# A change to a kernel

A Trainium2 kernel in raw Bass. Each change is traced through the code before it is run; then its result is given, and at the end why.

## The inputs

From the reference program:

~~~python
D_MODEL = 1024
BATCH = 1
SEQ = 512
DEPTH = 1
N_Q_HEADS = 16
N_KV_HEADS = 2
HEAD_DIM = 64
Q_GROUP = N_Q_HEADS // N_KV_HEADS
WINDOW = 128
BLOCK = 128
ATTN_W = N_Q_HEADS * HEAD_DIM
KV_W = N_KV_HEADS * HEAD_DIM
N_BUCKETS = 32
MAX_DISTANCE = 128
LRU_W = D_MODEL
LRU_BLOCKS = 8
LRU_BW = LRU_W // LRU_BLOCKS
CONV_W = 4
LRU_C = 8.0
N_EXPERTS = 16
N_GROUPS = 4
EXPERTS_PER_GROUP = N_EXPERTS // N_GROUPS
TOP_K = 2
EXPERT_FF = 512
ALPHA = (2 * DEPTH) ** 0.25
BETA = (8 * DEPTH) ** -0.25
LN_EPS = 1e-5
IN_SPLITS = (ATTN_W, KV_W, KV_W, LRU_W, LRU_W, D_MODEL, D_MODEL)
IN_W = sum(IN_SPLITS)
kernel_name = "hybrid_swa_rglru_grouped_moe_deepnorm_adaln"
~~~

The reference program's inputs, by name, type and shape:

~~~text
x: float32 [1, 512, 1024]
c: float32 [1, 1024]
ada_w: float32 [1, 1024, 6144]
ada_b: float32 [1, 6144]
w_in: float32 [1, 1024, 5376]
attn_sink: float32 [1, 16]
rel_bias: float32 [32, 16]
conv_w: float32 [1, 4, 1024]
conv_b: float32 [1, 1024]
lru_wa: float32 [1, 8, 128, 128]
lru_ba: float32 [1, 1024]
lru_wx: float32 [1, 8, 128, 128]
lru_bx: float32 [1, 1024]
lru_lambda: float32 [1, 1024]
w_out: float32 [1, 1024, 1024]
ln1_g: float32 [1, 1024]
ln1_b: float32 [1, 1024]
router_w: float32 [1024, 16]
router_b: float32 [16]
moe_w_gate: float32 [1, 16, 1024, 512]
moe_w_up: float32 [1, 16, 1024, 512]
moe_w_down: float32 [1, 16, 512, 1024]
ln2_g: float32 [1, 1024]
ln2_b: float32 [1, 1024]
~~~

## The kernel

This version passes the check below. Parts that the changes do not touch are left out, as marked.

~~~python
import math
from contextlib import ExitStack
import numpy as np
import concourse.bass as bass
from concourse import mybir
ALU = mybir.AluOpType
ACT = mybir.ActivationFunctionType
AX = mybir.AxisListType
F32 = mybir.dt.float32
F32R = mybir.dt.float32r
BF16 = mybir.dt.bfloat16
I32 = mybir.dt.int32
U32 = mybir.dt.uint32
P = 128
D = 1024
KT = D // P
T = 512
NT = T // P
NQ, HD = 16, 64
WIN = 128
NBUCKET, MAXDIST = 32, 128
NE, GRP, EPG = 16, 4, 4
FF = 512
FT = FF // P
ALPHA = 2 ** 0.25
EPS = 1e-5
LRU_C = 8.0
MASKED = -1e30
COL_Q, COL_K, COL_V, COL_LX = 0, 1024, 1152, 1280
COL_LG, COL_GA, COL_GB = 2304, 3328, 4352
TILES = ([("k", 0, COL_K), ("v", 0, COL_V)]
# ... lines 32 to 34 left out
         + [("gb", i, COL_GB + P * i) for i in range(KT)]
         + [("ga", i, COL_GA + P * i) for i in range(KT)])
NPROJ = len(TILES)
AT = {(kind, i): s for s, (kind, i, _) in enumerate(TILES)}
NSLOT = NPROJ + 1
SPLITS = ([[s + 2] for s in range(39)] + [[41, 42], [43, 44], [45, 46], [47, 48], [49]])
OUT_ORDER = [(t, k) for t in range(2) for k in range(KT)] + [(2, 0), (3, 0), (2, 1), (3, 1)] + [(t, k) for t in (2, 3) for k in range(2, KT)]
NU = 16
START = [13 + (3 * n) // 2 for n in range(NU)]
UNIT_AT = {s: n for n, s in enumerate(START)}
NA2 = 16
A2_BUFS = 3
A2_AT = [3 + (10 * n) // NA2 for n in range(NA2)]
SUB = 32
NOVER = 31
NBLK = NE + NOVER
TCOL = NBLK + 5
ZERO_ROW = (NBLK + 3) * SUB
NSLOTS = 3
ZERO_FROM = list(range(NE, NBLK + 4, 4))
ZERO_AT = 20
C_ID, C_LOW, C_HOT, C_TOK, C_EXP, C_LT, C_GT, C_COLG, C_SEL, C_END = 0, 128, 256, 640, 644, 660, 676, 692, 693, 709
C_IOTA, C_ROW, C_FLIP, C_SEQ = C_END, C_END + 64, C_END + 64 + P, C_END + 64 + 2 * P
FIRST, MORE, LAST, NUM, ORDER = 0, NE, 2 * NE, 3 * NE, 3 * NE + 1
NCTRL = ORDER + NE
NFREE = NE - 3
def constants():
    c = np.zeros((P, C_END + 64 + 3 * P), np.float32)
    c[:, C_ID:C_ID + P] = np.eye(P)
    c[:, C_LOW:C_LOW + P] = np.triu(np.ones((P, P)), 1)
    dist = np.arange(383) - 127
    exact = NBUCKET // 2
    d = np.maximum(dist, 0)
    df = np.maximum(d, 1).astype(np.float32)
    large = exact + (np.log(df / exact) / math.log(MAXDIST / exact) * (NBUCKET - exact)).astype(np.int32)
    bucket = np.where(d < exact, d, np.minimum(large, NBUCKET - 1))
    for j in range(383):
        if 0 <= dist[j] < WIN:
            c[bucket[j], C_HOT + j] = 1.0
        else:
            c[NBUCKET, C_HOT + j] = MASKED
    c[NBUCKET, C_HOT + 383] = MASKED
    c[:, C_TOK:C_TOK + NT] = np.arange(P)[:, None] + P * np.arange(NT)[None]
    c[:, C_EXP:C_EXP + NE] = np.arange(NE)
    i, j = np.arange(4)[:, None], np.arange(4)[None]
    c[:, C_LT:C_LT + 16] = np.where(i < j, 0.0, np.where(i > j, np.finfo(np.float32).tiny, 3e38)).ravel()
    c[:, C_SEL:C_SEL + NE] = np.arange(P)[:, None] % 32 == np.arange(NE)[None]
    c[:, C_COLG] = np.arange(P) // SUB
    c[:, C_IOTA:C_IOTA + 64] = np.arange(64)
    c[:, C_FLIP:C_FLIP + P] = np.eye(P)[::-1]
    c[:, C_SEQ:C_SEQ + P] = np.arange(P)
    c[:, C_ROW:C_ROW + P] = np.arange(P) % SUB
    return c
def hybrid_layer(nc, x, c, ada_w, ada_b, w_in, attn_sink, rel_bias, conv_w, conv_b, lru_wa, lru_ba,
                 lru_wx, lru_bx, lru_lambda, w_out, ln1_g, ln1_b, router_w, router_b, moe_w_gate,
                 moe_w_up, moe_w_down, ln2_g, ln2_b, consts, out):
    def dram(name, shape, dt=F32):
        return nc.dram_tensor(name, shape, dt, kind="Internal").ap()
    bias_vec_d = dram("bias_vec_d", [NQ, 384])
    mod_d = dram("mod_d", [2, 4, 512])
    u2_d = dram("u2_d", [T, D])
    y_d = dram("y_d", [(NBLK + 4) * SUB, D])
    ctx = ExitStack()
    with ctx:
        base = 16512
        top = [base]
        def region(nbytes):
            at = top[0]
            top[0] += nbytes
            assert top[0] <= 229344, top[0]
            return at
        def at(offset, name, shape, dt=F32):
            size = 4 * int(np.prod(shape[1:]))
            assert offset + size <= 229344, name
            return nc.alloc_sbuf_tensor_at(name, shape, dt, offset=offset), offset + size
        KB = 1024
        R_S = region(5 * KB + 768)
        R_A = region(16 * KB)
        R_B = region(16 * KB)
        R_W = region(36 * KB)
        R_Q = region(16 * KB)
        R_U = region(32 * KB)
        R_Y = region(16 * KB)
        R_Z = region(32 * KB)
        R_T = region(38 * KB)
        def small(name, shape, dt=F32):
            t, end = at(small.at, name, shape, dt)
            small.at = (end + 31) // 32 * 32
            assert small.at <= R_A
            return t
        small.at = R_S
        cst = small("cst", [P, C_END])
        ident = cst[:, C_ID:C_ID + P]
        ones = small("ones", [P, P])
        pcol = small("pcol", [P, 64])
# ... lines 130 to 144 left out
        epst = small("epst", [P, 1])
        yrow = small("yrow", [P, 2, NT], U32)
        idn = [small(f"idn{i}", [P, 1], U32) for i in range(2)]
        x_sb, _ = at(R_A, "x_sb", [P, NT, D])
        uT, _ = at(R_B, "uT", [P, KT, T])
# ... lines 150 to 221 left out
        def route(name, shape, dt=F32):
            t, route.at = at(route.at, name, shape, dt)
            route.at = (route.at + 31) // 32 * 32
            return t
        route.at = R_A
# ... lines 227 to 232 left out
        rank = route("rank", [P, NT * GRP, EPG])
        sel = route("sel", [P, NT * GRP, EPG])
        gsc = route("gsc", [P, NT, GRP])
        grank = route("grank", [P, NT, GRP])
# ... lines 237 to 258 left out
        at_pos = route("at_pos", [P, 2, NT, P], F32R)
        at_blk = route("at_blk", [P, 2, NT, TCOL], F32R)
        at_w = route("at_w", [P, 2, NT, TCOL])
        wtok = route("wtok", [P, 2, NT])
        assert route.at <= R_A + 16 * KB, route.at - R_A
        wgu, wdn = [], []
        for i, homes in enumerate(((R_Q, R_U + 16 * KB, R_Y), (R_Z, R_Z + 16 * KB, R_T), (R_B, R_W, R_W + 16 * KB))):
            wgu.append([at(homes[m], f"w{'gu'[m]}{i}", [P, KT, FF])[0] for m in range(2)])
            wdn.append(at(homes[2], f"wd{i}", [P, FT, D])[0])
        assert R_Z + 32 * KB == R_T and R_B + 16 * KB == R_W
        wg_first = wgu[0][0]
        wgu[0][0] = at(R_A, "wg0_later", [P, KT, FF])[0]
        o = R_T + 16 * KB
        xring = []
        for i in range(2):
            t_, o = at(o, f"xring{i}", [P, 256])
            xring.append(t_)
        xs, o = at(o, "xs", [P, KT, SUB])
        hsil, o = at(o, "hsil", [P, 256])
        h_sb, o = at(o, "h_sb", [P, FF // 4])
        hT, o = at(o, "hT", [P, FT, SUB])
        ysb = [at(R_W + 32 * KB + KB * i, f"ysb{i}", [P, 256])[0] for i in range(4)]
        gate2c, o = at(o, "gate2c", [P, 256])
        wcol, o = at(o, "wcol", [P, 64])
        g1r, o = at(o, "g1r", [P, D])
        b1r, o = at(o, "b1r", [P, D])
        idx, o = at(o, "idx", [P, TCOL], U32)
        o = (o + 31) // 32 * 32
        ctrl, o = at(o, "ctrl", [P, NCTRL], I32)
        assert o <= R_T + 38 * KB
        o = (o + 31) // 32 * 32
        tokf, o = at(o, "tokf", [P, TCOL])
        o = (o + 31) // 32 * 32
        iota_tok, o = at(o, "iota_tok", [P, P])
        scat = []
        for i in range(NT - 1):
            t_, o = at(o, f"scat{i}", [P, 4, P])
            scat.append(t_)
        assert o <= R_T + 38 * KB
        scat.append(at(R_T + 16 * KB, "scat_last", [P, 4, P])[0])
        g2r, be2r = g1r, b1r
        fsum = small("fsum", [P, NT, 3])
        fin = [[at(home + 4 * KB * i, f"fin{i}{j}", [P, D])[0] for j, home in enumerate((R_B, R_Z, R_Q))]
               for i in range(NT)]
        psum = ctx.enter_context(nc.psum_tensor("psum", [P, 8, 512], F32))
        bank = [psum[:, i, :] for i in range(8)]
        scores = psum[:, 2:4, :].rearrange("p a (b s) -> p a b s", b=2)
        ptps = psum[:, 4:6, :].rearrange("p a (b h q) -> p a b h q", b=2, h=2)
        XB = (1, 2, 3, 5)
        def late_rows(t):
            b = 4 - 4 * (t % 2)
            return psum[:, b:b + 4, 256 * (t // 2):256 * (t // 2) + 256]
        def sem(name):
            return ctx.enter_context(nc.semaphore(name))
# ... lines 313 to 318 left out
        dn_in = [sem(f"dn_in{i}") for i in range(NSLOTS)]
        gath = [sem(f"gath{i}") for i in range(2)]
        iota_in = sem("iota_in")
        bias_dma, bias_in0, bias_in1, flip_in = sem("bias_dma"), sem("bias_in0"), sem("bias_in1"), sem("flip_in")
# ... lines 323 to 330 left out
        names = """setup_done pcol_ps bvec_ps xT_ps u_even u_odd mod1_ps mod1_sb u_hi u_lo split_hi split_lo proj_ps evac
            pcol_sb exp_small dve_order c_done bvec_sb conv_done lr_ps li_ps er_done ti_done
            ix_done ta_done m2_done sqrt_done h_done sc_ps mod1_row logit_done exp_done pt_ps pt_sb o_ps pn_done
            ya_done sq_done g_arg g_tanh gelu_done yb_done y_done y_hi y_lo ada2_used
            mod2_raw mod2_row wout_ps wo_used ln_sqrt_in ln_sqrt x1_done u2_done u2T_ps u2T_sb part_ps part_sb logits_ps
            rt_exp_in rt_exp m_done pos_ps ctrl_done pool_went pe_went y_zero z_done idx_ready onehots idx_ps slotw wcol_ps
            fin_z fin_s fin_sqrt xs_rdy gu_ps silu_done h_done_m
            hT_sb d_ps y_ev fin_n fin_out v_ps v_sb idn_done pool_in t_done a2_done route_done exp_table pr_done pos_made x1_sum x1_mean
            scat_done scat_ps""".split()
        S = {n: sem(n) for n in names}
# ... lines 341 to 348 left out
        def load_gate_up(sp, e, slot, half):
            ks = slice(4 * half, 4 * half + 4)
            for m, v in enumerate((wg_v, wu_v)):
                sp.dma_start(wgu[slot][m][:, ks, :], v[e][:, ks, :]).then_inc(gu_in[slot][half], 16)
        def load_down(sp, e, slot):
            for half in range(2):
                sp.dma_start(wdn[slot][:, 2 * half:2 * half + 2, :], wd_v[e][:, half, :, :]).then_inc(dn_in[slot], 16)
        @block.sync
        def _(sp):
# ... lines 358 to 360 left out
            def load_x(q):
                sp.dma_start(x_sb[:, :, 512 * q:512 * q + 512], x_v[:, :, 512 * q:512 * q + 512]).then_inc(x_in[q], 16)
            def load_tile(t):
                if t >= 3:
                    sp.wait_ge(S["split_lo"], t - 2)
                if t < NPROJ:
                    col = TILES[t][2]
                    sp.dma_start(raw[t % 3][:, :].rearrange("p (k n) -> p k n", k=KT),
                                 w_in_v[:, :, col:col + P]).then_inc(raw_in[t % 3], 16)
                else:
                    k = t - NPROJ
                    sp.dma_start(raw[t % 3][:, :], w_out[0, k * P:(k + 1) * P, :]).then_inc(raw_in[t % 3], 16)
# ... lines 373 to 380 left out
            def load_bias(hg):
                if hg >= 2:
                    sp.wait_ge(S["logit_done"], 4 * (hg - 1))
                for par in range(2):
                    src = bass.AP(bias_vec_d.tensor, (4 * hg + par) * 384, [[1, P], [2 * 384, 2], [1, 256]])
                    sp.dma_start(bias[hg % 2][:, par, :, :], src).then_inc(bias_in[hg % 2], 16)
            sp.wait_ge(S["mod1_ps"], 8)
            sp.dma_start(wax[:, 0, :, :], lru_wa[0].rearrange("h i j -> i h j")).then_inc(lruw_in, 16)
# ... lines 389 to 407 left out
            def row_of(i):
                return mod_flat[i * D:(i + 1) * D].partition_broadcast(P)
# ... lines 410 to 423 left out
            def piece(e, slot, m, half):
                ks = slice(4 * half, 4 * half + 4)
                sp.dma_start(wgu[slot][m][:, ks, :], (wg_v, wu_v)[m][e][:, ks, :]).then_inc(gu_in[slot][half], 16)
            for m in range(2):
                for half in range(2):
                    sp.wait_ge(S["wo_used"], 2 * m + half + 1)
                    piece(1, 1, m, half)
            for half in range(2):
                sp.wait_ge(S["wo_used"], 5 + half)
                sp.dma_start(wdn[1][:, 2 * half:2 * half + 2, :], wd_v[1][:, half, :, :]).then_inc(dn_in[1], 16)
            sp.wait_ge(S["wo_used"], KT)
            sp.dma_start(iota[:, :], consts[:, C_IOTA:C_IOTA + 64 + P]).then_inc(iota_in, 16)
            for g in range(4):
                sp.dma_start(gate2c[32 * g:32 * g + 32, :],
                             mod_flat[2 * D + 256 * g:2 * D + 256 * g + 256].partition_broadcast(32)).then_inc(ln1_in, 16)
            sp.dma_start(iota_tok[:, :], consts[:, C_SEQ:C_SEQ + P]).then_inc(ln1_in, 16)
            for half in range(2):
                piece(2, 2, 0, half)
# ... lines 442 to 454 left out
            def expert_at(i):
                return sp.value_load(ctrl[0:1, i], min_val=3, max_val=NE - 1)
# ... lines 457 to 461 left out
            def last_block(i):
                return sp.value_load(ctrl[0:1, i], min_val=0, max_val=NBLK - 1)
            def refill(e, slot, last):
                sp.wait_ge(S["gu_ps"], last + 1)
                for half in range(2):
                    if slot > 0:
                        piece(e, slot, 0, half)
                    piece(e, slot, 1, half)
                sp.wait_ge(S["d_ps"], last + 1)
                load_down(sp, e, slot)
            with sp.Fori(1, 5) as trip:
                for slot in range(NSLOTS):
                    e = expert_at(bass.ds(3 * trip + (ORDER + slot), 1))
                    refill(e, slot, last_block(bass.ds(3 * trip + (LAST + slot - 3), 1)))
                e = expert_at(bass.ds(3 * trip + (ORDER + 3), 1))
                last = last_block(bass.ds(3 * trip + LAST, 1))
                sp.wait_ge(S["gu_ps"], last + 1)
                for half in range(2):
# ... lines 480 to 489 left out
        def _(pool):
# ... lines 491 to 502 left out
                            pool.dma_start(adab2[32 * gg:32 * gg + 32, h, :],
                                           ada_b[0, lo_:lo_ + 512].partition_broadcast(32)).then_inc(late_in, 16)
                    for h, v in enumerate((ln1_g, ln1_b)):
                        for g in range(2):
                            pool.dma_start(ln1row[64 + 32 * g:96 + 32 * g, h, :],
                                           v[0, g * 512:(g + 1) * 512].partition_broadcast(32)).then_inc(late_in, 16)
                    pool.dma_start(rw[:, :, 0:NE], router_w.rearrange("(k p) e -> p k e", p=P)).then_inc(late_in, 16)
                    pool.dma_start(rbr[:, :], router_b.rearrange("(a e) -> a e", a=1)).then_inc(late_in, 16)
                if n >= A2_BUFS:
                    pool.wait_ge(S["ada2_used"], n - A2_BUFS + 1)
                pool.dma_start(ada2[n % A2_BUFS][:, :], ada_v[:, j, (2 + 2 * half) * D:(4 + 2 * half) * D])\
                    .then_inc(ada2_sem[n % A2_BUFS], 16)
            pool.wait_ge(S["ada2_used"], NA2)
            pool.memset(zrow[:, :], 0.0).then_inc(S["z_done"], 1)
            pool.wait_ge(S["z_done"], 1)
            pool.wait_ge(mod2_out, 16 * 8)
            for n, first in enumerate(ZERO_FROM):
                pool.wait_ge(S["proj_ps"], ZERO_AT + n)
                blocks_ = min(4, NBLK + 4 - first)
                pool.dma_start(y_d[first * SUB:(first + blocks_) * SUB, :], zrow[0:blocks_ * SUB, :]).then_inc(S["y_zero"], 16)
            pool.wait_ge(S["y_zero"], 16 * len(ZERO_FROM))
            for q in u2_st:
                pool.wait_ge(q, 16)
            pool.wait_ge(S["idx_ready"], 1)
            def gather(par):
                pool.indirect_dma_start(xring[par][:, :], None, u2_g,
                                        bass.IndirectOffsetOnAxis(ap=idn[par][:, 0:1], axis=0)).then_inc(gath[par], 16)
            for par in range(2):
                pool.tensor_copy(idn[par][:, :], idx[:, par:par + 1]).then_inc(S["idn_done"], 1)
                pool.wait_ge(S["idn_done"], par + 1)
                gather(par)
            pool.wait_ge(S["ctrl_done"], 1)
            last = pool.value_load(ctrl[0:1, LAST + NE - 1:LAST + NE], min_val=NE - 1, max_val=NBLK - 1)
            base = (last // 4) * 4
            third_last = pool.value_load(ctrl[0:1, LAST + NE - 3:LAST + NE - 2], min_val=NE - 3, max_val=NBLK - 3)
            def next_gather(b, par):
                pool.wait_ge(S["xs_rdy"], b + 1)
                pool.sem_inc(S["pool_went"], 1)
                pool.tensor_copy(idn[par][:, :], idx[:, bass.ds(b + 2, 1)]).then_inc(S["idn_done"], 1)
                pool.wait_ge(S["idn_done"], b + 3)
                pool.sem_inc(S["pool_went"], 1)
                gather(par)
            with pool.Fori(0, base, 4) as b:
                for j in range(4):
                    next_gather(b + j, j % 2)
            for j in range(2):
                next_gather(base + j, j)
            for q in y_st:
                pool.wait_ge(q, base * 16 + 64)
            pool.sem_inc(S["pool_went"], 1)
            pool.wait_ge(S["gu_ps"], third_last + 1)
            pool.sem_inc(S["pool_went"], 1)
            for t in range(NT):
                for r in range(2):
                    pool.indirect_dma_start(fin[t][1 + r][:, :], None, y_d,
                                            bass.IndirectOffsetOnAxis(ap=yrow[:, r, t:t + 1], axis=0)).then_inc(fgather[t], 16)
        @block.scalar
        def _(act):
            A = act.activation
            act.dma_start(ccol[:, :], c[0].rearrange("(p j) -> p j", j=8)).then_inc(small_in, 16)
            act.dma_start(cst[:, C_ID:C_ID + P], consts[:, C_ID:C_ID + P]).then_inc(id_in, 16)
            act.wait_ge(S["setup_done"], 6)
            for g in range(4):
                act.dma_start(adab1[32 * g:32 * g + 1, :], ada_b[0, g * 512:(g + 1) * 512].rearrange("(a n) -> a n", a=1))\
                    .then_inc(adab_in, 16)
            for j, (a, b) in enumerate(((conv_w[0].rearrange("j (k p) -> (j k) p", p=P), 32),
# ... lines 569 to 573 left out
                act.dma_start(prm[r:r + b, :], a).then_inc(param_in, 16)
            act.dma_start(cst[:, P:C_END], consts[:, P:C_END]).then_inc(const_in, 16)
            act.wait_ge(small_in, 16)
            A(tiny[:, 0, :], ccol[:, :], ACT.Exp, scale=-1.0).then_inc(S["exp_small"], 1)
# ... lines 578 to 612 left out
            def evacuate(s):
# ... lines 614 to 631 left out
                elif kind == "gb":
                    act.wait_ge(S["gelu_done"], min(KT, KT - 1 + i))
                    if i >= 2:
                        act.wait_ge(S["yb_done"], i - 1)
                    A(gt[i % 2][:, :], b, ACT.Tanh, scale=0.5).then_inc(S["evac"], 1)
                else:
                    act.wait_ge(S["yb_done"], min(KT, KT - 1 + i))
                    if i >= 2:
                        act.wait_ge(S["y_done"], i - 1)
# ... lines 641 to 713 left out
            def ln_sqrt(t):
                act.wait_ge(S["ln_sqrt_in"], t + 1)
                A(rstd[:, t:t + 1], aggr[:, t, 1:2], ACT.Sqrt, bias=epst[:, 0:1]).then_inc(S["ln_sqrt"], 1)
            def store_u2(t):
                act.wait_ge(S["u2_done"], t + 1)
                act.dma_start(u2_d[t * P:(t + 1) * P, :], u2[t][:, :]).then_inc(u2_st[t], 16)
            def u2_columns(t):
                if t >= 2:
                    act.wait_ge(S["part_ps"], t - 1)
                for half in range(2):
                    act.wait_ge(S["u2T_ps"], 2 * t + half + 1)
                    A(u2T[t % 2][:, 4 * half:4 * half + 4, :], bank[4 + half].rearrange("p (k n) -> p k n", k=4), ACT.Copy)\
                        .then_inc(S["u2T_sb"], 1)
            def logit_parts(t):
                act.wait_ge(S["part_ps"], t + 1)
                if t >= 1:
                    act.wait_ge(S["logits_ps"], t)
                A(lgT[:, :], bank[6][:, 128:256], ACT.Copy).then_inc(S["part_sb"], 1)
# ... lines 732 to 768 left out
            def gated(b):
                act.wait_ge(S["gu_ps"], b + 1)
                A(hsil[64:128, :], psum[0:64, 0, 0:256], ACT.Silu).then_inc(S["silu_done"], 1)
            def y_store(b, q):
                act.wait_ge(S["y_ev"], b + 2)
                for g in range(4):
                    act.dma_start(y_v[g, bass.ds(b * SUB, SUB), :], ysb[q][32 * g:32 * g + 32, :]).then_inc(y_st[q], 16)
            for b in range(4):
                gated(b)
# ... lines 778 to 788 left out
            for j in range(1, 4):
                act.wait_ge(S["h_done_m"], base * 2 + 2 * j)
                gated(base + j)
            def moments(t):
                z, spare = fin[t][0][:, :], fin[t][1][:, :]
                act.wait_ge(S["fin_z"], t + 1)
                A(fsum[:, t, 1:2], fsum[:, t, 0:1], ACT.Copy, scale=-1.0 / D).then_inc(S["fin_s"], 1)
                act.wait_ge(S["fin_s"], 2 * t + 1)
                A(spare, z, ACT.Square, bias=fsum[:, t, 1:2], accum_out=fsum[:, t, 2:3]).then_inc(S["fin_s"], 1)
                act.wait_ge(S["fin_s"], 2 * t + 2)
                A(rstd[:, t:t + 1], fsum[:, t, 2:3], ACT.Sqrt, bias=epst[:, 0:1], scale=1.0 / D).then_inc(S["fin_sqrt"], 1)
# ... lines 800 to 804 left out
        def _(dve):
            V = nc.vector
            n_order = [0]
            def mark(ins):
                n_order[0] += 1
                ins.then_inc(S["dve_order"], 1)
                return n_order[0]
            def chain(ins):
                dve.wait_ge(S["dve_order"], mark(ins))
# ... lines 814 to 828 left out
            def split(t):
                dve.wait_ge(S["split_hi"], t + 1)
                if t < NPROJ:
                    r3 = raw[t % 3][:, :].rearrange("p (k n) -> p k n", k=KT)
                    V.tensor_tensor(wlo[t % 3][:, :, :], r3, whi[t % 3][:, :, :].bitcast(F32), ALU.subtract)\
                        .then_inc(S["split_lo"], 1)
                else:
                    k = t - NPROJ
                    V.tensor_tensor(wol[k][:, :], raw[t % 3][:, :], woh[k][:, :].bitcast(F32), ALU.subtract)\
                        .then_inc(S["split_lo"], 1)
# ... lines 839 to 847 left out
            def u_low(k):
                dve.wait_ge(S["u_hi"], k + 1)
                if k % 2 == 0:
                    dve.wait_ge(S["u_even"], k // 2 + 1)
                else:
                    dve.wait_ge(S["u_odd"], k // 2 + 1)
                V.tensor_tensor(ul[:, k, :], uT[:, k, :], uh[:, k, :].bitcast(F32), ALU.subtract).then_inc(S["u_lo"], 1)
# ... lines 855 to 993 left out
            for t in range(NT):
# ... lines 995 to 998 left out
                else:
                    dve.wait_ge(S["wo_used"], KT)
                if t >= 1:
                    dve.wait_ge(S["u2_done"], t)
# ... lines 1003 to 1018 left out
                V.scalar_tensor_tensor(u2[t][:, :], zt[:, :], rstd[:, t:t + 1], b2r[:, :], ALU.mult, ALU.add).then_inc(S["u2_done"], 1)
            dve.wait_ge(S["wo_used"], KT)
            mark(V.tensor_copy(low_b[:, :], cst[:, C_LOW:C_LOW + P]))
            mark(V.tensor_copy(ones_b[:, :], ones[:, :]))
# ... lines 1023 to 1032 left out
            def ranks(out3, in3, n):
                i_of = in3.unsqueeze(3).to_broadcast([P, n, 4, 4])
                j_of = in3.unsqueeze(2).to_broadcast([P, n, 4, 4])
                ge = cge[:, 0:16 * n].rearrange("p (g i j) -> p g i j", i=4, j=4)
                flat = cge[:, 0:16 * n].rearrange("p (g m) -> p g m", m=16)
                chain(V.tensor_tensor(ge, i_of, j_of, ALU.subtract))
                chain(V.tensor_tensor(flat, flat, cst[:, C_LT:C_LT + 16].unsqueeze(1).to_broadcast([P, n, 16]), ALU.is_ge))
                chain(V.tensor_reduce(out3, cge[:, 0:16 * n].rearrange("p (g i j) -> p g j i", i=4, j=4), AX.X, ALU.add))
            sc3 = sc[:, :, :].rearrange("p t (g e) -> p (t g) e", g=GRP)
            ranks(rank[:, :, :], sc3, 16)
            chain(V.scalar_tensor_tensor(sel[:, :, :], rank[:, :, :], 2.0, sc3, ALU.is_lt, ALU.mult))
            chain(V.tensor_reduce(gsc[:, :, :].rearrange("p t g -> p (t g)"), sel[:, :, :], AX.X, ALU.add))
            ranks(grank[:, :, :], gsc[:, :, :], 4)
            chain(V.tensor_scalar(grank[:, :, :], grank[:, :, :], 0.0, None, ALU.is_equal))
            gb_ = grank[:, :, :].rearrange("p t g -> p (t g)").unsqueeze(2).to_broadcast([P, 16, 4])
            for r in range(2):
                v = r2[:, r, :, :].rearrange("p t (g e) -> p (t g) e", g=GRP)
                k_ = mark(V.scalar_tensor_tensor(v, rank[:, :, :], float(r), gb_, ALU.is_equal, ALU.mult))
            dve.wait_ge(S["dve_order"], k_)
            V.tensor_tensor(mm[:, :, :], r2[:, 0, :, :], r2[:, 1, :, :], ALU.add).then_inc(S["m_done"], 1)
            two = [P, 2, NT, NE]
            def of_choice(out_, v4):
                chain(V.tensor_tensor(t128[:, :, :, :], r2[:, :, :, :], v4, ALU.mult))
                return mark(V.tensor_reduce(out_, t128[:, :, :, :], AX.X, ALU.add))
# ... lines 1057 to 1061 left out
            pos = bank[7][:, 0:64].rearrange("p (t e) -> p t e", t=NT)
            mark(V.tensor_scalar(cntq[:, :], bank[7][:, 64:80], 1.0 / SUB, None, ALU.mult))
            chain(V.tensor_tensor(t128[:, :, :, :], r2[:, :, :, :], pos.unsqueeze(1).to_broadcast(two), ALU.mult))
            dve.wait_ge(iota_in, 16)
# ... lines 1066 to 1072 left out
            dve.wait_ge(S["dve_order"], k_pr)
            k_wb = mark(V.tensor_scalar(prq[:, :, :], pr[:, :, :], 1.0 / SUB, None, ALU.mult))
            ebc = cst[:, C_EXP:C_EXP + NE]
            free = slice(3, NE)
            dve.wait_ge(S["dve_order"], k_ovc)
            k_key = mark(V.scalar_tensor_tensor(key[:, :], ovc[:, :], float(NE), ebc, ALU.mult, ALU.add))
            mark(V.tensor_scalar(blocks[:, :], ovc[:, :], 1.0, None, ALU.add))
            mark(V.tensor_copy(pos_e[:, 0:3], ebc[:, 0:3]))
# ... lines 1081 to 1093 left out
            dve.wait_ge(S["dve_order"], k_wb)
            V.scalar_tensor_tensor(pr[:, :, :], wb[:, :, :], -float(SUB), pr[:, :, :], ALU.mult, ALU.add).then_inc(S["pr_done"], 1)
            dve.wait_ge(S["dve_order"], k_s)
            k_d = mark(V.tensor_scalar(down2[:, free], smaller[:, free], -2.0, float(2 * NFREE - 1), ALU.mult, ALU.add))
            mark(V.tensor_scalar(ends[:, free], smaller[:, free], 0.0, float(NFREE), ALU.is_equal, ALU.mult))
            dve.wait_ge(S["dve_order"], k_d)
            chain(V.scalar_tensor_tensor(down2[:, free], smaller[:, free], 2.0, down2[:, free], ALU.mult, ALU.min))
            chain(V.scalar_tensor_tensor(pos_e[:, free], down2[:, free], 2.0, ends[:, free], ALU.add, ALU.add))
            square = [P, NE, NE]
            earlier = cge[:, 0:NE * NE].rearrange("p (e f) -> p e f", f=NE)
            chain(V.tensor_tensor(earlier, pos_e[:, :].unsqueeze(2).to_broadcast(square),
                                  pos_e[:, :].unsqueeze(1).to_broadcast(square), ALU.is_gt))
            chain(V.tensor_tensor(earlier, earlier, blocks[:, :].unsqueeze(1).to_broadcast(square), ALU.mult))
            chain(V.tensor_reduce(first_e[:, :], earlier, AX.X, ALU.add))
            k_fr = of_choice(fr[:, :, :], first_e[:, :].unsqueeze(1).unsqueeze(1).to_broadcast(two))
            dve.wait_ge(S["dve_order"], k_fr)
            chain(V.tensor_tensor(fr[:, :, :], fr[:, :, :], wb[:, :, :], ALU.add))
            for t in range(NT):
                for r in range(2):
                    V.tensor_scalar(at_blk[:, r, t, :], iota[:, 0:TCOL], fr[:, r, t:t + 1], cst[:, C_TOK + t:C_TOK + t + 1],
                                    ALU.is_equal, ALU.mult).then_inc(S["onehots"], 1)
            k_tok = mark(V.tensor_tensor(wtok[:, :, :], wr[:, :, :], wsum[:, :].unsqueeze(1).to_broadcast([P, 2, NT]), ALU.mult))
            dve.wait_ge(S["idx_ps"], 1)
            V.tensor_scalar(idx[:, :], bank[7][:, 128:128 + TCOL], 4.0, cst[:, C_COLG:C_COLG + 1], ALU.mult, ALU.add)\
                .then_inc(S["idx_ready"], 1)
            mark(V.tensor_copy(tokf[:, :], bank[7][:, 128:128 + TCOL]))
            dve.wait_ge(S["dve_order"], k_tok)
            for t in range(NT):
                for r in range(2):
                    V.tensor_scalar(at_w[:, r, t, :], iota[:, 0:TCOL], fr[:, r, t:t + 1], wtok[:, r, t:t + 1],
                                    ALU.is_equal, ALU.mult).then_inc(S["slotw"], 1)
            at_place = cge[:, 0:NE * NE].rearrange("p (q e) -> p q e", e=NE)
            picked = cgt[:, 0:NE * NE].rearrange("p (q e) -> p q e", e=NE)
            chain(V.tensor_tensor(at_place, pos_e[:, :].unsqueeze(1).to_broadcast(square),
                                  ebc.unsqueeze(2).to_broadcast(square), ALU.is_equal))
            def pick(col, of_expert):
                chain(V.tensor_tensor(picked, at_place, of_expert.unsqueeze(1).to_broadcast(square), ALU.mult))
                chain(V.tensor_reduce(ctrlf[:, col:col + NE], picked, AX.X, ALU.add))
            pick(ORDER, ebc)
            pick(MORE, ovc[:, :])
            def x_columns(n, landed):
                dve.wait_ge(gath[n], landed)
                V.transpose(xs[:, :, :].rearrange("p k i -> p (k i)"),
                            xring[n][:, :].rearrange("i (p k) -> i k p", k=KT)).then_inc(S["xs_rdy"], 1)
            x_columns(0, 16)
            pick(FIRST, first_e[:, :])
            chain(V.tensor_tensor(ctrlf[:, LAST:LAST + NE], ctrlf[:, FIRST:FIRST + NE], ctrlf[:, MORE:MORE + NE], ALU.add))
            chain(V.tensor_scalar(ctrlf[:, NUM:NUM + 1], ctrlf[:, LAST + NE - 1:LAST + NE], 1.0, None, ALU.add))
            V.tensor_copy(ctrl[:, :], ctrlf[:, :]).then_inc(S["ctrl_done"], 1)
            chain(V.tensor_scalar(yrf[:, :, :], fr[:, :, :], float(SUB), None, ALU.mult))
            chain(V.tensor_tensor(yrf[:, :, :], yrf[:, :, :], pr[:, :, :], ALU.add))
            last_f = ctrlf[:, LAST + NE - 1:LAST + NE]
            chain(V.tensor_scalar(whole[:, :], iota[:, 1:16], 4.0, last_f, ALU.mult, ALU.is_le))
            chain(V.tensor_reduce(first_late[:, :], whole[:, :], AX.X, ALU.add))
            mark(V.tensor_scalar(yrs[:, :, :], yrf[:, :, :], -float(ZERO_ROW), None, ALU.add))
            chain(V.tensor_scalar(first_late[:, :], first_late[:, :], 4.0 * SUB, None, ALU.mult))
            chain(V.scalar_tensor_tensor(yrs[:, :, :], yrf[:, :, :], first_late[:, 0:1], yrs[:, :, :], ALU.is_lt, ALU.mult))
            V.tensor_scalar(yrow[:, :, :], yrs[:, :, :], float(ZERO_ROW), None, ALU.add).then_inc(S["route_done"], 1)
            dve.wait_ge(S["route_done"], 1)
            dve.wait_ge(S["wcol_ps"], 1)
            chain(V.tensor_copy(wcol[:, 0:TCOL], bank[7][:, 256:256 + TCOL]))
            def next_x_columns(b, par, landed):
                dve.wait_ge(S["gu_ps"], b + 1)
                x_columns(par, landed)
            def gate_times_up(b, again=True):
                dve.wait_ge(S["silu_done"], b + 1)
                if again:
                    dve.wait_ge(S["hT_sb"], b)
                for a in range(2):
                    V.tensor_tensor(h_sb[64 * a:64 * a + 64, :], psum[64:128, 0, P * a:P * a + P],
                                    hsil[64:128, P * a:P * a + P], ALU.mult).then_inc(S["h_done_m"], 1)
            def h_columns(b, again=True):
                dve.wait_ge(S["h_done_m"], b * 2 + 2)
                if again:
                    dve.wait_ge(S["d_ps"], b)
                V.transpose(hT[:, :, :].rearrange("p k i -> p (k i)"), h_sb[:, :].rearrange("i (p k) -> i k p", k=FT))\
                    .then_inc(S["hT_sb"], 1)
            def settle(t):
                z = x1[:, t, :]
                if t < NT - 1:
                    chain(V.scalar_tensor_tensor(z, z, aggr[:, t, 0:1], g1r[:, :], ALU.subtract, ALU.mult))
                else:
                    chain(V.scalar_tensor_tensor(z, z, fsum[:, t, 1:2], g1r[:, :], ALU.add, ALU.mult))
                V.scalar_tensor_tensor(z, z, rstd[:, t:t + 1], b1r[:, :], ALU.mult, ALU.add).then_inc(S["x1_done"], 1)
            def y_weighted(b, q, stored):
                dve.wait_ge(S["d_ps"], b + 1)
                dve.wait_ge(y_st[q], stored)
                V.scalar_tensor_tensor(ysb[q][:, :], bank[3][:, 0:256], wcol[:, bass.ds(b, 1)], gate2c[:, :],
                                       ALU.mult, ALU.mult).then_inc(S["y_ev"], 1)
            next_x_columns(0, 1, 16)
            gate_times_up(0, again=False)
            h_columns(0, again=False)
            dve.wait_ge(ln1_in, 16 * 7)
            mark(V.tensor_scalar(rstd[:, :], rstd[:, :], ALPHA, None, ALU.mult))
            chain(V.tensor_scalar(b1r[:, :], b1r[:, :], ALPHA, None, ALU.mult))
            settle(0)
            for b in range(1, NT):
                next_x_columns(b, (b + 1) % 2, 16 * ((b + 1) // 2) + 16)
                gate_times_up(b)
                h_columns(b)
                y_weighted(b - 1, b - 1, 64)
                settle(b)
            last = dve.value_load(ctrl[0:1, LAST + NE - 1:LAST + NE], min_val=NE - 1, max_val=NBLK - 1)
            base = (last // 4) * 4
            with dve.Fori(NT, base, 4) as b:
                for j in range(4):
                    next_x_columns(b + j, (j + 1) % 2, b * 8 + (16 * ((j + 1) // 2) + 16))
                    gate_times_up(b + j)
                    h_columns(b + j)
                    if j == 0:
                        y_weighted(b - 1, 3, b * 16)
                    else:
                        y_weighted(b + (j - 1), j - 1, b * 16 + 64)
            def scatter_rows(q):
                for t in range(NT):
                    V.tensor_scalar(scat[t][:, q, :], iota_tok[:, :], float(P * t), tokf[:, bass.ds(base + q, 1)],
                                    ALU.add, ALU.is_equal).then_inc(S["scat_done"], 1)
            for j in range(4):
                if j < 3:
                    next_x_columns(base + j, (j + 1) % 2, base * 8 + (16 * ((j + 1) // 2) + 16))
                gate_times_up(base + j)
                h_columns(base + j)
                if j == 0:
                    y_weighted(base - 1, 3, base * 16)
                else:
                    y_weighted(base + (j - 1), j - 1, base * 16 + 64)
                if j == 2:
                    dve.wait_ge(S["xs_rdy"], base + 4)
                    scatter_rows(0)
                    scatter_rows(1)
                if j == 3:
                    scatter_rows(2)
                    scatter_rows(3)
            y_weighted(base + 3, 3, base * 16 + 64)
            dve.wait_ge(rows_in, 16 * 5)
            dve.wait_ge(S["x1_done"], NT)
            def by_bank(row):
                return row.rearrange("p (g n) -> p g n", g=4)
            def residual(t):
                z = fin[t][0]
                dve.wait_ge(fgather[t], 32)
                if t < 2:
                    chain(V.tensor_tensor(x1[:, t, :], x1[:, t, :], fin[t][1][:, :], ALU.add))
                dve.wait_ge(S["scat_ps"], t + 1)
                V.tensor_tensor_reduce(by_bank(z[:, :]), by_bank(x1[:, t, :]), late_rows(t), 1.0, 0.0, ALU.add, ALU.add,
                                       fsum[:, t, 0:1]).then_inc(S["fin_z"], 1)
            def normalise(t):
                z = fin[t][0]
                dve.wait_ge(S["fin_sqrt"], t + 1)
                chain(V.reciprocal(rstd[:, t:t + 1], rstd[:, t:t + 1]))
                chain(V.scalar_tensor_tensor(z[:, :], z[:, :], fsum[:, t, 1:2], g2r[:, :], ALU.add, ALU.mult))
                V.scalar_tensor_tensor(z[:, :], z[:, :], rstd[:, t:t + 1], be2r[:, :], ALU.mult, ALU.add)\
                    .then_inc(S["fin_out"], 1)
# ... lines 1247 to 1252 left out
        def _(pe):
            mmul = nc.tensor.matmul
            def modulate(j, weights, out_, done, turn=0):
                for g in range(4):
                    r = 32 * ((g + turn) % 4)
                    ins = mmul(out_[r:r + 32, :], cact[:, j:j + 1].to_broadcast([P, 32]),
                               weights[:, g * 512:(g + 1) * 512], start=(j == 0), stop=(j == 7))
                ins.then_inc(done, 1)
            pe.wait_ge(S["c_done"], 1)
            for j in range(8):
                pe.wait_ge(ada1_sem[j], 16)
                modulate(j, ada1[:, j, :], bank[4], S["mod1_ps"])
                if j == 6:
# ... lines 1266 to 1270 left out
                    pe.wait_ge(const_in, 16)
                    mmul(psum[0:NQ, 6, 0:384], rbs[:, :], cst[0:NBUCKET + 1, C_HOT:C_HOT + 384], start=True, stop=True)\
                        .then_inc(S["bvec_ps"], 1)
            pe.wait_ge(S["mod1_row"], 1)
# ... lines 1275 to 1379 left out
            def to_router(t):
                pe.wait_ge(S["u2_done"], t + 1)
                for half in range(2):
                    if t >= 1:
                        pe.wait_ge(S["u2T_sb"], 2 * t - 1 + half)
                    for k in range(4 * half, 4 * half + 4):
                        ins = nc.tensor.transpose(psum[:, 4 + half, (k % 4) * P:(k % 4 + 1) * P],
                                                  u2[t][:, k * P:(k + 1) * P], ident)
                    ins.then_inc(S["u2T_ps"], 1)
            def logit_parts(t):
                if t == 0:
                    pe.wait_ge(late_in, 16 * 14)
                if t >= 1:
                    pe.wait_ge(S["part_sb"], t)
                for half in range(2):
                    pe.wait_ge(S["u2T_sb"], 2 * t + half + 1)
                    for g in range(4):
                        ins = mmul(psum[32 * g:32 * g + 32, 6, 128:256], rw[:, 4 * half + g, :], u2T[t % 2][:, 4 * half + g, :],
                                   start=(half == 0), stop=(half == 1), skip_group_check=True)
                ins.then_inc(S["part_ps"], 1)
            def logits(t):
                pe.wait_ge(S["part_sb"], t + 1)
                o_ = bank[6][:, t * NE:(t + 1) * NE]
                mmul(o_, ones[0:1, :], rbr[:, :], start=True, stop=False, skip_group_check=True)
                mmul(o_, lgT[:, :], cst[:, C_SEL:C_SEL + NE], start=False, stop=True, skip_group_check=True)\
                    .then_inc(S["logits_ps"], 1)
            def out_product(t, n, k):
                o_ = bank[2 * (t % 2) + n]
                a, b = yh[:, k, t * P:(t + 1) * P], yl[:, k, t * P:(t + 1) * P]
                cols = slice(n * 512, (n + 1) * 512)
                mmul(o_, a, woh[k][:, cols], start=(k == 0), stop=False)
                mmul(o_, a, wol[k][:, cols], start=False, stop=False)
                return mmul(o_, b, woh[k][:, cols], start=False, stop=(k == KT - 1))
            def out_tiles():
                for t, k in OUT_ORDER:
# ... lines 1415 to 1426 left out
                    if t == NT - 1:
                        ins.then_inc(S["wo_used"], 1)
                    elif k == KT - 1:
                        ins.then_inc(S["wout_ps"], 2)
# ... lines 1431 to 1453 left out
            def slot_weights():
                for t in range(NT):
                    for r in range(2):
                        pe.wait_ge(S["slotw"], 2 * t + r + 1)
                        ins = mmul(bank[7][:, 256:256 + TCOL], at_pos[:, r, t, :].bitcast(F32), at_w[:, r, t, :],
                                   start=(t == 0 and r == 0), stop=(t == NT - 1 and r == 1), skip_group_check=True)
                ins.then_inc(S["wcol_ps"], 1)
            def warm():
                pe.wait_ge(gu_in[0][0], 32)
                for k in range(2):
                    mmul(bank[4], ident, wg_first[:, k, :], start=True, stop=True)
            warm()
            slot_weights()
            def gate_up(b, slot, landed=None, first=False, again=True):
                gate = wg_first if first else wgu[slot][0]
                if not first or again:
# ... lines 1470 to 1480 left out
            def down(b, slot, landed):
                pe.wait_ge(S["hT_sb"], b + 1)
                pe.wait_ge(S["y_ev"], b + 1)
                pe.wait_ge(dn_in[slot], landed)
                for k in range(FT):
                    for g in range(4):
                        ins = mmul(psum[32 * g:32 * g + 32, 3, 0:256], hT[:, k, :],
                                   wdn[slot][:, k, g * 256:(g + 1) * 256], start=(k == 0), stop=(k == FT - 1))
                ins.then_inc(S["d_ps"], 1)
            def more_blocks(first, more, slot, landed, of_first=False):
                with pe.If(more > 0):
                    with pe.Fori(0, more) as j:
                        b = first + 1 + j
                        gate_up(b, slot, first=of_first)
                        down(b - 1, slot, landed)
# ... lines 1496 to 1530 left out
_INS = ["x", "c", "ada_w", "ada_b", "w_in", "attn_sink", "rel_bias", "conv_w", "conv_b", "lru_wa", "lru_ba",
        "lru_wx", "lru_bx", "lru_lambda", "w_out", "ln1_g", "ln1_b", "router_w", "router_b", "moe_w_gate",
        "moe_w_up", "moe_w_down", "ln2_g", "ln2_b"]
def kernel(**inputs):
# ... lines 1535 to 1538 left out
    for name in _INS + ["consts"]:
        a = constants() if name == "consts" else np.ascontiguousarray(inputs[name])
        arrays[f"in_{name}_dram"] = a
        args.append(nc.dram_tensor(f"in_{name}_dram", a.shape, mybir.dt.from_np(a.dtype), kind="ExternalInput").ap())
    out = nc.dram_tensor("out_0_dram", (1, T, D), F32, kind="ExternalOutput").ap()
# ... lines 1544 to 1547 left out
~~~

## The check

Each version is built for the chip and then run in the instruction-level simulator with its race detector on. The run must end, and the outputs must be finite and agree with the reference within bounds. A version can fail by a data race, a semaphore race, a deadlock, NaN or inf, wrong values, a read of memory that it has not written, or a refusal by the build. The simulator fills memory that was never written with NaN and refuses most reads of bytes that still belong to an earlier tile.

## Change 1, to the kernel above

~~~diff
--- before.py
+++ after.py
@@ -53,7 +53,7 @@
 NSLOTS = 3
 ZERO_FROM = list(range(NE, NBLK + 4, 4))
 ZERO_AT = 20
-C_ID, C_LOW, C_HOT, C_TOK, C_EXP, C_LT, C_GT, C_COLG, C_SEL, C_END = 0, 128, 256, 640, 644, 660, 676, 692, 693, 709
+C_ID, C_LOW, C_HOT, C_TOK, C_EXP, C_LT, C_GT, C_COLG, C_SEL, C_TOP, C_END = 0, 128, 256, 640, 644, 660, 676, 692, 693, 709, 710
 C_IOTA, C_ROW, C_FLIP, C_SEQ = C_END, C_END + 64, C_END + 64 + P, C_END + 64 + 2 * P
 FIRST, MORE, LAST, NUM, ORDER = 0, NE, 2 * NE, 3 * NE, 3 * NE + 1
 NCTRL = ORDER + NE
@@ -74,12 +74,13 @@
         else:
             c[NBUCKET, C_HOT + j] = MASKED
     c[NBUCKET, C_HOT + 383] = MASKED
-    c[:, C_TOK:C_TOK + NT] = np.arange(P)[:, None] + P * np.arange(NT)[None]
+    c[:, C_TOK:C_TOK + NT] = np.arange(P)[:, None] + P * np.arange(NT)[None] - T
     c[:, C_EXP:C_EXP + NE] = np.arange(NE)
     i, j = np.arange(4)[:, None], np.arange(4)[None]
     c[:, C_LT:C_LT + 16] = np.where(i < j, 0.0, np.where(i > j, np.finfo(np.float32).tiny, 3e38)).ravel()
     c[:, C_SEL:C_SEL + NE] = np.arange(P)[:, None] % 32 == np.arange(NE)[None]
-    c[:, C_COLG] = np.arange(P) // SUB
+    c[:, C_COLG] = np.arange(P) // SUB + 4 * T
+    c[:, C_TOP] = np.where(np.arange(P) % SUB == 0, 4 * T - 1, 5 * T)
     c[:, C_IOTA:C_IOTA + 64] = np.arange(64)
     c[:, C_FLIP:C_FLIP + P] = np.eye(P)[::-1]
     c[:, C_SEQ:C_SEQ + P] = np.arange(P)
@@ -282,7 +283,7 @@
         wcol, o = at(o, "wcol", [P, 64])
         g1r, o = at(o, "g1r", [P, D])
         b1r, o = at(o, "b1r", [P, D])
-        idx, o = at(o, "idx", [P, TCOL], U32)
+        idx, o = at(o, "idx", [P, TCOL])
         o = (o + 31) // 32 * 32
         ctrl, o = at(o, "ctrl", [P, NCTRL], I32)
         assert o <= R_T + 38 * KB
@@ -521,14 +522,20 @@
                 blocks_ = min(4, NBLK + 4 - first)
                 pool.dma_start(y_d[first * SUB:(first + blocks_) * SUB, :], zrow[0:blocks_ * SUB, :]).then_inc(S["y_zero"], 16)
             pool.wait_ge(S["y_zero"], 16 * len(ZERO_FROM))
+            pool.wait_ge(S["wo_used"], KT)
+            for par in range(2):
+                pool.memset(xring[par][:, :], 0.0).then_inc(S["z_done"], 1)
+            pool.wait_ge(S["z_done"], 3)
             for q in u2_st:
                 pool.wait_ge(q, 16)
             pool.wait_ge(S["idx_ready"], 1)
             def gather(par):
                 pool.indirect_dma_start(xring[par][:, :], None, u2_g,
-                                        bass.IndirectOffsetOnAxis(ap=idn[par][:, 0:1], axis=0)).then_inc(gath[par], 16)
+                                        bass.IndirectOffsetOnAxis(ap=idn[par][:, 0:1], axis=0),
+                                        bounds_check=4 * T - 1, oob_is_err=False).then_inc(gath[par], 16)
+            top_row = cst[:, C_TOP:C_TOP + 1]
             for par in range(2):
-                pool.tensor_copy(idn[par][:, :], idx[:, par:par + 1]).then_inc(S["idn_done"], 1)
+                nc.gpsimd.tensor_tensor(idn[par][:, :], idx[:, par:par + 1], top_row, ALU.min).then_inc(S["idn_done"], 1)
                 pool.wait_ge(S["idn_done"], par + 1)
                 gather(par)
             pool.wait_ge(S["ctrl_done"], 1)
@@ -538,7 +545,7 @@
             def next_gather(b, par):
                 pool.wait_ge(S["xs_rdy"], b + 1)
                 pool.sem_inc(S["pool_went"], 1)
-                pool.tensor_copy(idn[par][:, :], idx[:, bass.ds(b + 2, 1)]).then_inc(S["idn_done"], 1)
+                nc.gpsimd.tensor_tensor(idn[par][:, :], idx[:, bass.ds(b + 2, 1)], top_row, ALU.min).then_inc(S["idn_done"], 1)
                 pool.wait_ge(S["idn_done"], b + 3)
                 pool.sem_inc(S["pool_went"], 1)
                 gather(par)
@@ -1206,7 +1213,7 @@
                         y_weighted(b + (j - 1), j - 1, b * 16 + 64)
             def scatter_rows(q):
                 for t in range(NT):
-                    V.tensor_scalar(scat[t][:, q, :], iota_tok[:, :], float(P * t), tokf[:, bass.ds(base + q, 1)],
+                    V.tensor_scalar(scat[t][:, q, :], iota_tok[:, :], float(P * t - T), tokf[:, bass.ds(base + q, 1)],
                                     ALU.add, ALU.is_equal).then_inc(S["scat_done"], 1)
             for j in range(4):
                 if j < 3:
~~~

### Trace

1. The hunks in order.
 - Constants: a new column C_TOP=709, with C_END going from 709 to 710. C_IOTA, C_ROW, C_FLIP and C_SEQ follow C_END.
 - `constants()`: C_TOK is lowered by T=512, C_COLG is raised by 4T=2048, and C_TOP is 2047 on partitions 0, 32, 64, 96 and 2560 elsewhere.
 - `idx`: U32 becomes F32 at the same place.
 - Pool: a wait on wo_used, two memsets of xring and a wait z_done>=3.
 - Gather: `bounds_check=4 * T - 1, oob_is_err=False`.
 - idn: the copy becomes a min with `top_row`, at two sites.
 - `scatter_rows`: the added scalar becomes P*t-512.

2. Space. `cst` takes 4*710 = 2840 bytes where it took 2836. `small` rounds to 32, and both give 2848, so nothing after it moves. `idx` is 4 bytes per element in both dtypes. The array from `constants()` is sized from C_END, so it grows with it. C_SEL covers 693 to 708, so column 709 does not overlap it.

3. Does the new column arrive before it is read? `act.dma_start(cst[:, P:C_END], consts[:, P:C_END])` covers columns 128 to 709 and signals const_in. Pool prints no wait on const_in before `top_row`. It does wait `idx_ready`, which DVE raises on the instruction that reads `cst[:, C_COLG:...]` from that same DMA. DVE's read must already follow the load, so the order passes through DVE to Pool. This closes.

4. Token arithmetic. `at_blk` is (iota == fr) times C_TOK, in F32R. Values were 0..511 and are now -512..-1, integers of no larger magnitude than 512, multiplied by a one-hot. Per slot, bank 7 columns 128 and up hold tok-512 for a filled slot and 0 (perhaps -0.0) for an empty one.
 - Filled: 4*(tok-512) + p//32 + 2048 = 4*tok + p//32. Token 0, group 0 gives 0; token 511, group 3 gives 2047.
 - Empty: 2048 + p//32, from 2048 to 2051.
 All are exact in fp32 and non-negative, so the conversion to U32 in idn is exact as well.

5. The min. A filled slot keeps its index, since it is at most 2047 and C_TOP is at least 2047. An empty slot on p%32==0 becomes 2047, a legal row. An empty slot elsewhere stays at 2048..2051, above bounds_check 2047. With `oob_is_err=False` those rows are skipped. `u2_d` [512,1024] seen as rows of 256 has 2048 rows, so 2047 is the last; the view `u2_g` itself is in unseen lines, but the old indices 4*tok+g imply it.

6. Is the new op legal? GpSimd reads two F32 [P,1] SBUF operands and writes a U32 [P,1] in SBUF. PSUM is not involved: idx is the SBUF copy made by DVE. The Trainium skill's GPSIMD page says its ordinary elementwise path computes in fp32, which suits these values. The page's warning about one Q7 core reading what another wrote does not bite: inputs come from DVE and DMA, each core works on its own partitions, and `pool.wait_ge(S["idn_done"], par + 1)` precedes the DMA. Counts of idn_done stay 1, 2, then b+3.

7. Skipped rows: what lies in xring? Before the first gather, `pool.memset(xring[par][:, :], 0.0)` fills both buffers with zero. z_done goes 1 (zrow), 2, 3, and `pool.wait_ge(S["z_done"], 3)` can only pass after both; the earlier wait for 1 is passed before these increments are issued. So memset to gather is ordered, and gath to DVE's transpose carries it on. Block 0 reads zeros or data. Block 2 in ring 0 may keep rows of block 0, which are finite. A middle case, b=6: idn[0] gets column 8 after xs_rdy>=7, and the DVE read of ring 0 for block 6 is finished by then, so the write after read is ordered.

8. Does rubbish in an empty slot reach the output? `at_w` is untouched, so wcol is 0 there and ysb is finite times 0. Real slots never share a row with an empty one: the matmul keeps slot i in output row i. The row-2047 fill of slot 0 of each group is finite too.

9. The memset comes earlier than the old first write of xring. Does it hit live bytes? xring0 and xring1 are at R_T+16K to R_T+18K. SP's refills give the earlier tenant: expert 1's pieces at R_Z wait wo_used 1 to 4 for four 8 KiB halves, and `wdn[1]` at R_T waits 5 and 6. So w_out pieces appear to take 8 KiB per k, and k=6 covers R_T+16K to R_T+24K, freed at wo_used 7. Pool waits 8. PE raises wo_used once per k at t==NT-1, the last use of each piece. SP itself loads gate2c and iota_tok in this area after that same wait.

10. Could a tile written after wo_used 8 (low_b, ones_b or another routing tile) sit in those 2 KiB? DVE writes low_b and ones_b after `dve.wait_ge(S["wo_used"], KT)`, and their addresses are in left-out lines. The visible routing tiles are in R_A, ending within R_A+16K. No printed line puts one on xring; this remains an unseen-address risk, and `zrow` likewise. `scat_last` shares R_T+16K, but DVE writes it only after `xs_rdy >= base + 4`, far later.

11. Waiting cycle? Pool now waits wo_used 8 before u2_st. u2_st[3] and idx_ready already depend on wo_used 8 through DVE, and y_zero comes before. PE's out product needs nothing further from Pool beyond what is already issued. No cycle.

12. The late scatter. `iota_tok + (P*t - T) == tokf`. For t=0, q any: 0-512=-512 matches token 0. For the last t=3: 127+384-512=-1 matches token 511. An empty slot's 0 matches nothing; formerly it matched token 0 with weight 0. The sum is the same. Both users of tokf and C_TOK that are printed are shifted together; `V.tensor_scalar(idx...)` takes the shifted COLG.

13. Trailing blocks. In the tail, gathers run to column base+3, at most 35, below TCOL=52. A fully empty block has four legal rows at 2047 and 124 skipped, so the DMA still moves data, and the count of 16 in gath is what DVE expects: 16*((b+1)//2)+16 as before.

14. Weighing. The shifts cancel in idx, in tokf and in scatter_rows; initialisation, bounds and counts hold. The riskiest new access is the early memset of xring, closed by `pool.wait_ge(S["wo_used"], KT)` as far as printed lines reach. What is left is an unseen tenant of those bytes, or a refusal of the mixed-dtype min. The forecast is that the version passes.

Verdict before the run: it passes the check (chance of passing: 80 in 100).

### Result

The version was refused by the build.

~~~text
AssertionError: tensor_tensor on nc.gpsimd: an integer min needs in0, in1 and out of one dtype, got dt.float32, dt.float32 and dt.uint32 (neuron-cc: NCC_EBIR028 "Integer TensorTensor operation min requires matching dtypes for all operands"); convert first, or use nc.vector.tensor_tensor
  line 1551, in kernel: hybrid_layer(nc, *args, out)
  line 490, in hybrid_layer: @block.gpsimd
  line 538, in _: nc.gpsimd.tensor_tensor(idn[par][:, :], idx[:, par:par + 1], top_row, ALU.min).then_inc(S["idn_done"], 1)
~~~

## Trying a fix

The message says that an integer min on `nc.gpsimd` needs `in0`, `in1` and `out` of one dtype, and got float32, float32 and uint32. These are `idx[:, par:par + 1]`, `top_row` and `idn[par]`, which is U32 because it feeds the indirect DMA. The change set this off by turning a plain copy into `tensor_tensor` with `ALU.min`; its U32 output makes the min an integer one. The `next_gather` line has the same mix and would be refused next. A repair must supply clamped uint32 indices without a mixed `tensor_tensor` min on GpSimd. The message allows `nc.vector.tensor_tensor`, so one DVE min over all columns serves both sites: `tokf` holds the fp32 sum beforehand, `idx` is U32 again, and Pool copies matching dtypes.

~~~diff
--- before.py
+++ after.py
@@ -284,5 +284,5 @@
         g1r, o = at(o, "g1r", [P, D])
         b1r, o = at(o, "b1r", [P, D])
-        idx, o = at(o, "idx", [P, TCOL])
+        idx, o = at(o, "idx", [P, TCOL], U32)
         o = (o + 31) // 32 * 32
         ctrl, o = at(o, "ctrl", [P, NCTRL], I32)
@@ -534,7 +534,6 @@
                                         bass.IndirectOffsetOnAxis(ap=idn[par][:, 0:1], axis=0),
                                         bounds_check=4 * T - 1, oob_is_err=False).then_inc(gath[par], 16)
-            top_row = cst[:, C_TOP:C_TOP + 1]
             for par in range(2):
-                nc.gpsimd.tensor_tensor(idn[par][:, :], idx[:, par:par + 1], top_row, ALU.min).then_inc(S["idn_done"], 1)
+                pool.tensor_copy(idn[par][:, :], idx[:, par:par + 1]).then_inc(S["idn_done"], 1)
                 pool.wait_ge(S["idn_done"], par + 1)
                 gather(par)
@@ -546,5 +545,5 @@
                 pool.wait_ge(S["xs_rdy"], b + 1)
                 pool.sem_inc(S["pool_went"], 1)
-                nc.gpsimd.tensor_tensor(idn[par][:, :], idx[:, bass.ds(b + 2, 1)], top_row, ALU.min).then_inc(S["idn_done"], 1)
+                pool.tensor_copy(idn[par][:, :], idx[:, bass.ds(b + 2, 1)]).then_inc(S["idn_done"], 1)
                 pool.wait_ge(S["idn_done"], b + 3)
                 pool.sem_inc(S["pool_went"], 1)
@@ -1122,6 +1121,8 @@
             k_tok = mark(V.tensor_tensor(wtok[:, :, :], wr[:, :, :], wsum[:, :].unsqueeze(1).to_broadcast([P, 2, NT]), ALU.mult))
             dve.wait_ge(S["idx_ps"], 1)
-            V.tensor_scalar(idx[:, :], bank[7][:, 128:128 + TCOL], 4.0, cst[:, C_COLG:C_COLG + 1], ALU.mult, ALU.add)\
+            chain(V.tensor_scalar(tokf[:, :], bank[7][:, 128:128 + TCOL], 4.0, cst[:, C_COLG:C_COLG + 1], ALU.mult, ALU.add))
+            V.tensor_tensor(idx[:, :], tokf[:, :], cst[:, C_TOP:C_TOP + 1].to_broadcast([P, TCOL]), ALU.min)\
                 .then_inc(S["idx_ready"], 1)
+            dve.wait_ge(S["idx_ready"], 1)
             mark(V.tensor_copy(tokf[:, :], bank[7][:, 128:128 + TCOL]))
             dve.wait_ge(S["dve_order"], k_tok)
~~~

Both Pool sites again copy uint32 to uint32, and the min runs on DVE, as the message permits. `chain` orders the sum before the min, and the wait on `idx_ready` orders the min before `tokf` is rewritten. No tile grows, and the counts of `idx_ready` and `idn_done` stay. The refusal may have hidden a fault in the bounds-checked gather or in the early memset of `xring`, whose former tenants are partly unprinted; passing remains more likely than not. Chance of passing: 76 in 100.

The patched version passed the check.

The run confirms that the mixed min was the refusal and that the bounds-checked gather and the early `xring` memset pass the check; it was not run on a chip. The patch cures the fault for the check. It gives up the per-block min on Pool and the F32 `idx`, and makes DVE wait for `idx_ready` before it rewrites `tokf`; no run tested whether that wait is needed.

## Why change 1 failed

The message itself states the rule that decides the case: for `tensor_tensor` on `nc.gpsimd`, an integer min needs both inputs and the output of one dtype. Before the change no such min stood on Pool. `idx` and `idn` were both U32, and each Pool site was a one-input `pool.tensor_copy` between them, while the arithmetic that produced the indices ran on DVE.

On a chip. The build refuses this version, so no program exists and nothing reaches a chip.

The trace in hindsight. Step 6 went wrong. It asked "Is the new op legal?", listed "two F32 [P,1] SBUF operands" and "a U32 [P,1]", and answered from the GPSIMD page's remark that the ordinary elementwise path computes in fp32. That remark concerns how values are computed. It was taken as leave to mix dtypes, which it does not give. The same passage of the Trainium skill makes its exact integer add depend on both inputs and the output being of one 32-bit integer dtype, a sign that dtype agreement can matter on this engine. Step 14 did name "a refusal of the mixed-dtype min", but left it open and still forecast a pass.

Step 5 is right about the effect of the min: it only moves empty slots on partitions 0, 32, 64 and 96 to 2047, and the patched version keeps the same clamp.

Step 13 gives a false bound. The printed limit on `last` is NBLK-1 = 46, so `base` may be 44 and the gathers may run to column 47, not 35. That is still below TCOL=52, so its conclusion on the columns stands.

To carry over. For a `tensor_tensor` min on `nc.gpsimd`, write down the dtypes of in0, in1 and out from their declarations: the builder refuses one with a uint32 output and two float32 inputs, which counted as an integer min, whatever precision the engine computes in; such a min can go to `nc.vector.tensor_tensor`, as the message says and the patch does.
